# Re-timing of the gated-linear-attention (GLA) stages in the event list of the hybrid attention layer

A Trainium2 kernel in Tile, reviewed for correctness before it was run.

## The reference

~~~python
import math
import jax, jax.numpy as jnp
from jax import lax
import numpy as np
D_MODEL = 1024
BATCH = 1
SEQ = 1024
DEPTH = 1
D_MIX = D_MODEL
GLA_HEADS = 4
GLA_DV = D_MIX // 2 // GLA_HEADS
GLA_DK = GLA_DV // 2
GLA_LOWRANK = 16
GLA_TAU = 16.0
GLA_CHUNK = 64
SWA_HEADS = 8
SWA_KV_HEADS = 2
SWA_HD = (D_MIX - GLA_HEADS * GLA_DV) // SWA_HEADS
SWA_WINDOW = 128
D_FF = 2816
CONV_K = 3
EPS = 1e-6
GLA_Q = GLA_HEADS * GLA_DK
GLA_K = GLA_HEADS * GLA_DK
GLA_V = GLA_HEADS * GLA_DV
GLA_R = GLA_HEADS * GLA_DV
SWA_Q = SWA_HEADS * SWA_HD
SWA_K = SWA_KV_HEADS * SWA_HD
SWA_V = SWA_KV_HEADS * SWA_HD
SPLITS = (GLA_Q, GLA_K, GLA_V, GLA_R, GLA_LOWRANK, SWA_Q, SWA_K, SWA_V)
P_IN = sum(SPLITS)
kernel_name = "hymba_gla_swa_sink_convffn"
def alibi_slopes(n_heads):
    return np.array([2.0 ** (-8.0 * (h + 1) / n_heads) for h in range(n_heads)], dtype=np.float32)
def rms_norm(x, g):
    xf = x.astype(jnp.float32)
    y = xf * lax.rsqrt(jnp.mean(xf * xf, axis=-1, keepdims=True) + EPS)
    return (y * g.astype(jnp.float32)).astype(x.dtype)
def split_cols(z, sizes):
    idx = np.cumsum(sizes)[:-1].tolist()
    return jnp.split(z, idx, axis=-1)
def gla_chunked(q, k, v, log_a):
    B, L, H, dk = q.shape
    dv = v.shape[-1]
    C = GLA_CHUNK
    n = L // C
    def chunk(t):
        return t.astype(jnp.float32).reshape(B, n, C, H, t.shape[-1]).transpose(0, 3, 1, 2, 4)
    q, k, v, log_a = chunk(q), chunk(k), chunk(v), chunk(log_a)
    b = jnp.cumsum(log_a, axis=-2)
    b_last = b[..., -1:, :]
    qe = q * jnp.exp(b)
    ke = k * jnp.exp(-b)
    causal = jnp.tril(jnp.ones((C, C), dtype=bool))
    A = jnp.einsum('bhncd,bhnsd->bhncs', qe, ke)
    A = jnp.where(causal, A, 0.0)
    o_intra = jnp.einsum('bhncs,bhnsv->bhncv', A, v)
    kd = k * jnp.exp(b_last - b)
    chunk_state = jnp.einsum('bhncd,bhncv->bhndv', kd, v)
    decay = jnp.exp(b_last[..., 0, :])
    def step(S, inp):
        dec, cs = inp
        return S * dec[..., None] + cs, S
    S0 = jnp.zeros((B, H, dk, dv), jnp.float32)
    _, S_prev = lax.scan(step, S0, (jnp.moveaxis(decay, 2, 0), jnp.moveaxis(chunk_state, 2, 0)))
    S_prev = jnp.moveaxis(S_prev, 0, 2)
    o_inter = jnp.einsum('bhncd,bhndv->bhncv', qe, S_prev)
    o = o_intra + o_inter
    return o.transpose(0, 2, 3, 1, 4).reshape(B, L, H, dv)
def swa_sink_attention(q, k, v, sinks):
    B, L, Hq, hd = q.shape
    Hkv = k.shape[2]
    G = Hq // Hkv
    W = SWA_WINDOW
    nb = L // W
    qb = q.reshape(B, nb, W, Hkv, G, hd)
    kb = k.reshape(B, nb, W, Hkv, hd)
    vb = v.reshape(B, nb, W, Hkv, hd)
    pad = ((0, 0), (1, 0), (0, 0), (0, 0), (0, 0))
    kk = jnp.concatenate([jnp.pad(kb, pad)[:, :-1], kb], axis=2)
    vv = jnp.concatenate([jnp.pad(vb, pad)[:, :-1], vb], axis=2)
    s = jnp.einsum('bnqkgd,bnskd->bnkgqs', qb, kk,
                   preferred_element_type=jnp.float32) * (1.0 / math.sqrt(hd))
    i = jnp.arange(W)[:, None]
    j = jnp.arange(2 * W)[None, :]
    dist = (W + i - j).astype(jnp.float32)
    key_abs = (jnp.arange(nb)[:, None, None] - 1) * W + j[None]
    mask = (dist >= 0) & (dist < W) & (key_abs >= 0)
    slopes = jnp.asarray(alibi_slopes(Hq)).reshape(Hkv, G)
    s = s - slopes[:, :, None, None] * dist
    s = jnp.where(mask[None, :, None, None], s, -jnp.inf)
    sink = sinks.astype(jnp.float32).reshape(Hkv, G)[None, None, :, :, None, None]
    m = jnp.maximum(jnp.max(s, axis=-1, keepdims=True), sink)
    p = jnp.exp(s - m)
    denom = jnp.sum(p, axis=-1, keepdims=True) + jnp.exp(sink - m)
    p = p / denom
    o = jnp.einsum('bnkgqs,bnskd->bnqkgd', p, vv.astype(jnp.float32))
    return o.reshape(B, L, Hq * hd)
def causal_dwconv(u, w, b):
    K = w.shape[0]
    L = u.shape[1]
    up = jnp.pad(u, ((0, 0), (K - 1, 0), (0, 0)))
    out = up[:, 0:L] * w[0]
    for j in range(1, K):
        out = out + up[:, j:j + L] * w[j]
    return out + b
def hybrid_layer(x, mix_norm, w_in, w_alpha2, b_alpha, gla_norm, q_norm, k_norm, sinks,
                 w_out, ffn_norm, w_up, conv_w, conv_b, w_down):
    B, L, _ = x.shape
    dt = x.dtype
    h = rms_norm(x, mix_norm)
    z = h @ w_in
    gq, gk, gv, gr, glr, sq, sk, sv = split_cols(z, SPLITS)
    log_a = jax.nn.log_sigmoid((glr @ w_alpha2 + b_alpha).astype(jnp.float32)) / GLA_TAU
    gq = gq.reshape(B, L, GLA_HEADS, GLA_DK) * (GLA_DK ** -0.5)
    gk = gk.reshape(B, L, GLA_HEADS, GLA_DK)
    gv = gv.reshape(B, L, GLA_HEADS, GLA_DV)
    o_gla = gla_chunked(gq, gk, gv, log_a.reshape(B, L, GLA_HEADS, GLA_DK))
    o_gla = rms_norm(o_gla, gla_norm).reshape(B, L, GLA_V)
    o_gla = (o_gla * jax.nn.silu(gr.astype(jnp.float32))).astype(dt)
    sq = rms_norm(sq.reshape(B, L, SWA_HEADS, SWA_HD), q_norm)
    sk = rms_norm(sk.reshape(B, L, SWA_KV_HEADS, SWA_HD), k_norm)
    sv = sv.reshape(B, L, SWA_KV_HEADS, SWA_HD)
    o_swa = swa_sink_attention(sq, sk, sv, sinks).astype(dt)
    x = x + jnp.concatenate([o_gla, o_swa], axis=-1) @ w_out
    h2 = rms_norm(x, ffn_norm)
    u = causal_dwconv(h2 @ w_up, conv_w, conv_b)
    a, bval = jnp.split(u, 2, axis=-1)
    return x + (jax.nn.silu(a) * bval) @ w_down
def setup_inputs(seed: int = 0) -> dict:
    key = jax.random.key(seed)
    ks = jax.random.split(key, 16)
    f = jnp.float32
    def nrm(k, shape, scale):
        return jax.random.normal(k, shape, f) * scale
    return {
        "x": nrm(ks[0], (BATCH, SEQ, D_MODEL), 1.0),
        "mix_norm": 1.0 + nrm(ks[1], (DEPTH, D_MODEL), 0.02),
        "w_in": nrm(ks[2], (DEPTH, D_MODEL, P_IN), D_MODEL ** -0.5),
        "w_alpha2": nrm(ks[3], (DEPTH, GLA_LOWRANK, GLA_Q), GLA_LOWRANK ** -0.5),
        "b_alpha": nrm(ks[4], (DEPTH, GLA_Q), 0.1),
        "gla_norm": 1.0 + nrm(ks[5], (DEPTH, GLA_DV), 0.02),
        "q_norm": 1.0 + nrm(ks[6], (DEPTH, SWA_HD), 0.02),
        "k_norm": 1.0 + nrm(ks[7], (DEPTH, SWA_HD), 0.02),
        "sinks": nrm(ks[8], (DEPTH, SWA_HEADS), 0.5),
        "w_out": nrm(ks[9], (DEPTH, D_MIX, D_MODEL), (2.0 * D_MIX) ** -0.5),
        "ffn_norm": 1.0 + nrm(ks[10], (DEPTH, D_MODEL), 0.02),
        "w_up": nrm(ks[11], (DEPTH, D_MODEL, 2 * D_FF), D_MODEL ** -0.5),
        "conv_w": nrm(ks[12], (DEPTH, CONV_K, 2 * D_FF), CONV_K ** -0.5),
        "conv_b": nrm(ks[13], (DEPTH, 2 * D_FF), 0.02),
        "w_down": nrm(ks[14], (DEPTH, D_FF, D_MODEL), (2.0 * D_FF) ** -0.5),
    }
def reference(x, mix_norm, w_in, w_alpha2, b_alpha, gla_norm, q_norm, k_norm, sinks,
              w_out, ffn_norm, w_up, conv_w, conv_b, w_down):
    for l in range(DEPTH):
        x = hybrid_layer(x, mix_norm[l], w_in[l], w_alpha2[l], b_alpha[l], gla_norm[l],
                         q_norm[l], k_norm[l], sinks[l], w_out[l], ffn_norm[l], w_up[l],
                         conv_w[l], conv_b[l], w_down[l])
    return x
_drawn_inputs = setup_inputs
def setup_inputs(seed=0):
    import zlib
    import numpy as np
    out = dict(_drawn_inputs(seed))
    spreads = {}
    factors = {'mix_norm': 3.936,
     'b_alpha': 4.297,
     'gla_norm': 7.862,
     'q_norm': 8.0,
     'k_norm': 8.0,
     'sinks': 7.554,
     'ffn_norm': 5.391,
     'conv_b': 5.35}
    for name, (base, spread) in spreads.items():
        noise = np.random.default_rng([zlib.crc32(name.encode()), seed]).standard_normal(out[name].shape)
        drawn = base * np.exp(spread * noise) if base else spread * noise
        out[name] = __import__('jax').numpy.asarray(drawn.astype(out[name].dtype))
    for name, factor in factors.items():
        out[name] = (out[name] * factor).astype(out[name].dtype)
    return out
~~~

## The kernel before

This version gave wrong values:

~~~text
output 0 (1, 1024, 1024): relative error 2.412e-01 (under 2e-2 is asked for); farthest at (0, 770, 326): 48.61993408203125 for -38.09386444091797
~~~

~~~python
import math
from contextlib import ExitStack
import concourse.bass as bass
import concourse.tile as tile
from concourse import mybir
from concourse.masks import make_identity
from concourse._compat import with_exitstack
F32 = mybir.dt.float32
F32R = mybir.dt.float32r
I32 = mybir.dt.int32
AF = mybir.ActivationFunctionType
ALU = mybir.AluOpType
AX = mybir.AxisListType
PSUM = bass.MemoryType.PSUM
P = 128
T = 1024
D = 1024
NT = T // P
KD = D // P
DFF = 2816
NCH = DFF // P
HD = 64
EPS = 1e-6
NEG = -1.0e30
PASSES = ((0, 0), (0, 1), (1, 0))
@with_exitstack
def hymba_layer_kernel(ctx, tc, x, mix_norm, w_in, w_alpha2, b_alpha, gla_norm,
                       q_norm, k_norm, sinks, w_out, ffn_norm, w_up, conv_w,
                       conv_b, w_down, out):
    nc = tc.nc
    act, dve, pool, pe, sp = nc.scalar, nc.vector, nc.gpsimd, nc.tensor, nc.sync
    act.preload_act_table_set("natural_log_exp_and_others")
    x = x[0]
    w_in = w_in[0]
    w_out = w_out[0]
    w_up = w_up[0]
    w_down = w_down[0]
    out = out[0]
    base = ctx.enter_context(tc.tile_pool(name="base", bufs=1))
    ps2 = ctx.enter_context(tc.tile_pool(name="ps2", bufs=2, space=PSUM))
    ps1 = ctx.enter_context(tc.tile_pool(name="ps1", bufs=4, space=PSUM))
    def bank2(name):
        return ps2.tile([P, 1024], F32, tag="b2", name=name)
    def bank(name):
        return ps1.tile([P, 512], F32, tag="b", name=name)
    big = base.tile([P, NT, KD, 2, P], F32R, name="big")
    RAW_BUFS, W_BUFS = 3, 10
    def raw_tile(name):
        return base.tile([P, 1024], F32, tag="raw", name=name, bufs=RAW_BUFS)
    def w_tile(name, p=None, tag="w", bufs=W_BUFS):
        return (p or base).tile([P, 2, 512], F32R, tag=tag, name=name, bufs=bufs)
    def split(src, hi, lo, eng=None):
        act.copy(hi, src)
        (eng or pool).tensor_sub(lo, src, hi.bitcast(F32))
    ident = base.tile([P, P], F32, name="ident")
    make_identity(nc, ident)
    st = ExitStack()
    gl_q = st.enter_context(tc.tile_pool(name="gl_q", bufs=1, side="right"))
    sg = ExitStack()
    gl = sg.enter_context(tc.tile_pool(name="gl", bufs=1))
    sx = ExitStack()
    px = sx.enter_context(tc.tile_pool(name="px", bufs=1, side="right"))
    mixn = px.tile([P, D], F32, name="mixn")
    dist = gl.tile([P, 256], F32, name="dist")
    disti = gl.tile([P, 512], F32, tag="k2", name="disti", bufs=4)[:, 0:256].bitcast(I32)
    pool.iota(disti, pattern=[[1, 256]], base=-P, channel_multiplier=-1)
    pool.tensor_copy(dist, disti)
    pool.affine_select(out=dist, in_=dist, pattern=[[-1, 256]], compare_op=ALU.is_ge,
                       fill=NEG, base=P, channel_multiplier=1)
    pool.affine_select(out=dist, in_=dist, pattern=[[1, 256]], compare_op=ALU.is_ge,
                       fill=NEG, base=-1, channel_multiplier=-1)
    slope_n = gl.tile([P, 8], F32, name="slope_n")
    islope = gl.tile([P, 8], F32, name="islope")
    qscale = gl.tile([P, 8], F32, name="qscale")
    for h in range(8):
        pool.memset(slope_n[:, h:h + 1], -(2.0 ** -(h + 1)))
        pool.memset(islope[:, h:h + 1], 2.0 ** (h + 1))
        pool.memset(qscale[:, h:h + 1], 0.125 * 2.0 ** (h + 1))
    mhalf = base.tile([P, 8], F32, name="mhalf")
    pool.memset(mhalf, -0.5)
    def tri_block(dst_f, fill_base, cmp_upper):
        pool.memset(dst_f, 1.0)
        for c in range(2):
            v = dst_f[:, c * 64:(c + 1) * 64]
            if cmp_upper:
                pool.affine_select(out=v, in_=v, pattern=[[1, 64]], compare_op=ALU.is_ge,
                                   fill=0.0, base=c * 64, channel_multiplier=-1)
                if c == 1:
                    pool.affine_select(out=v, in_=v, pattern=[[0, 64]], compare_op=ALU.is_ge,
                                       fill=0.0, base=-64, channel_multiplier=1)
            else:
                pool.affine_select(out=v, in_=v, pattern=[[-1, 64]], compare_op=ALU.is_ge,
                                   fill=0.0, base=-c * 64 - 1, channel_multiplier=1)
                if c == 0:
                    pool.affine_select(out=v, in_=v, pattern=[[0, 64]], compare_op=ALU.is_ge,
                                       fill=0.0, base=63, channel_multiplier=-1)
    tri_f = gl.tile([P, 512], F32, tag="k2", name="tri_f", bufs=4)
    tri_a, tri_b = tri_f[:, 0:P], tri_f[:, P:2 * P]
    tri_block(tri_a, 0, True)
    tri_block(tri_b, 0, False)
    tri = gl.tile([P, 2, P], F32R, name="tri")
    dve.tensor_scalar(tri[:, 0], tri_a, 1.0 / 16.0, None, op0=ALU.mult)
    dve.tensor_scalar(tri[:, 1], tri_b, 1.0 / 16.0, None, op0=ALU.mult)
    amask = gl.tile([P, 2, 256], I32, name="amask")
    for i in range(4):
        pool.tensor_copy(amask[:, i // 2, (i % 2) * P:(i % 2 + 1) * P], tri_a)
    ind = gl.tile([P, 2], F32, name="ind")
    pool.memset(ind, 0.0)
    for c in range(2):
        pool.memset(ind[c * 64:(c + 1) * 64, c:c + 1], 1.0 / 16.0)
    def load_x(t):
        xt = px.tile([P, D], F32, tag="xt", name=f"xt_{t}", bufs=2)
        sp.dma_start(xt, x[t * P:(t + 1) * P, :])
        return xt
    def rms_scale(ss, n, w, name, p, tag, bufs=3):
        v = p.tile([P, w], F32, tag=tag + "v", name=name + "v", bufs=bufs)
        dve.tensor_scalar(v, ss, 1.0 / n, EPS, op0=ALU.mult, op1=ALU.add)
        r = p.tile([P, w], F32, tag=tag + "r", name=name + "r", bufs=bufs)
        pool.tensor_tensor(r, v, mhalf[:, :w], ALU.pow)
        return r
    def norm_to_big(t, src, gain, p, tag):
        h = p.tile([P, D], F32, tag=tag + "h", name=f"{tag}h_{t}", bufs=1)
        ss = p.tile([P, 1], F32, tag=tag + "ss", name=f"{tag}ss_{t}", bufs=2)
        act.activation(h, src, AF.Square, accum_out=ss)
        r = rms_scale(ss, D, 1, f"{tag}{t}", p, tag)
        dve.scalar_tensor_tensor(h, src, r[:, 0:1], gain, op0=ALU.mult, op1=ALU.mult)
        pt = bank2(f"{tag}pt_{t}")
        for k in range(KD):
            pe.transpose(pt[:, k * P:(k + 1) * P], h[:, k * P:(k + 1) * P], ident)
        ptv = pt.rearrange("p (k c) -> p k c", k=KD)
        act.copy(big[:, t, :, 0, :], ptv)
        dve.tensor_sub(big[:, t, :, 1, :], ptv, big[:, t, :, 0, :].bitcast(F32))
    def load_cols(c0, n, name, lo_eng=None):
        ws = []
        for k2 in range(KD // 2):
            raw = raw_tile(f"{name}raw{k2}")
            rv = raw[:, :2 * n].rearrange("p (a n) -> p a n", a=2)
            sp.dma_start(rv, w_in[k2 * 2 * P:(k2 + 1) * 2 * P, c0:c0 + n]
                         .rearrange("(a p) n -> p a n", p=P))
            for a in range(2):
                w = w_tile(f"{name}w{k2 * 2 + a}")
                eng = lo_eng if (lo_eng is not None and (k2 * 2 + a) % 2) else None
                split(rv[:, a, :], w[:, 0, :n], w[:, 1, :n], eng)
                ws.append(w)
        return ws
    def dense(t, ws, n, name):
        pb = bank(name)
        for k in range(KD):
            for i, (ra, rb) in enumerate(PASSES):
                pe.matmul(pb[:, :n], lhsT=big[:, t, k, ra, :], rhs=ws[k][:, rb, :n],
                          start=(k == 0 and i == 0), stop=(k == KD - 1 and i == 2))
        return pb
    qo = gl_q.tile([P, NT, 512], F32, name="qo")
    la = gl.tile([P, NT, 256], F32, name="la")
    kt = gl.tile([P, 2, T + P], F32R, name="kt")
    vv = gl.tile([P, NT, P], F32, name="vv")
    pool.memset(kt[:, :, 0:P].bitcast(F32), 0.0)
    sinkb = gl.tile([P, 8], F32, name="sinkb")
    sinks_s = gl.tile([P, 8], F32, name="sinks_s")
    qkn = gl.tile([P, 2], F32, name="qkn")
    wqk = gl.tile([P, 1], F32, name="wqk")
    wa = gl.tile([17, 256], F32, name="wa")
    glan = gl.tile([P, 1], F32, name="glan")
    def load_small():
        sp.dma_start(sinkb, sinks.partition_broadcast(P).rearrange("p o h -> p (o h)"))
        for g in range(2):
            sp.dma_start(qkn[g * 64:(g + 1) * 64, 0:1], q_norm.rearrange("o d -> d o"))
            sp.dma_start(qkn[g * 64:(g + 1) * 64, 1:2], k_norm.rearrange("o d -> d o"))
        sp.dma_start(glan, gla_norm.rearrange("o d -> d o"))
        sp.dma_start(wa[0:16, :], w_alpha2[0])
        sp.dma_start(wa[16:17, :], b_alpha)
        dve.tensor_mul(sinks_s, sinkb, islope)
        dve.tensor_mul(wqk, qkn[:, 0:1], qkn[:, 1:2])
    def k2_tile(name):
        return gl.tile([P, 512], F32, tag="k2", name=name, bufs=4)
    def k4_tile(name, dt=F32):
        return gl.tile([P, 1024], dt, tag="k4", name=name, bufs=5)
    def head_rms(ps_ap, nh, name):
        sq = k2_tile(name + "sq")
        act.activation(sq[:, :nh * HD], ps_ap, AF.Square)
        ss = gl.tile([P, 8], F32, tag="hss", name=name + "ss", bufs=3)
        dve.tensor_reduce(ss[:, :nh], sq[:, :nh * HD].rearrange("p (h d) -> p h d", d=HD),
                          op=ALU.add, axis=AX.X)
        return rms_scale(ss[:, :nh], HD, nh, name, gl, f"hr{nh}")
    def q_post(t, pb):
        r = head_rms(pb, 8, f"q{t}")
        rs = gl.tile([P, 8], F32, tag="rs", name=f"rs{t}", bufs=2)
        dve.tensor_mul(rs, r, qscale)
        dve.tensor_tensor(
            qo[:, t, :].rearrange("p (j g d) -> p g j d", j=4, g=2),
            pb.rearrange("p (g j d) -> p g j d", g=2, j=4),
            rs.rearrange("p (g j o) -> p g j o", g=2, o=1).broadcast_to((P, 2, 4, HD)),
            ALU.mult)
    def kvl_post(t, pb):
        r = head_rms(pb[:, 0:P], 2, f"k{t}")
        act.copy(vv[:, t, :], pb[:, P:2 * P])
        gn = gl.tile([P, 17], F32, tag="gn", name=f"gn{t}", bufs=2)
        pool.memset(gn[:, 16:17], 1.0)
        dve.tensor_copy(gn[:, 0:16], pb[:, 256:272])
        kn = gl.tile([P, P], F32, tag="kn", name=f"kn{t}", bufs=1)
        dve.tensor_tensor(kn.rearrange("p (g d) -> p g d", g=2),
                          pb[:, 0:P].rearrange("p (g d) -> p g d", g=2),
                          r.rearrange("p (g o) -> p g o", o=1).broadcast_to((P, 2, HD)),
                          ALU.mult)
        pt = bank(f"kpt{t}")
        pe.transpose(pt[:, 0:P], kn, ident)
        pe.transpose(pt[0:17, P:2 * P], gn, ident)
        c = (t + 1) * P
        act.activation(kt[:, 0, c:c + P], pt[:, 0:P], AF.Copy, scale=wqk)
        dve.scalar_tensor_tensor(kt[:, 1, c:c + P], pt[:, 0:P], wqk, kt[:, 0, c:c + P].bitcast(F32),
                                 op0=ALU.mult, op1=ALU.subtract)
        gt = gl.tile([17, P], F32, tag="gt", name=f"gt{t}", bufs=1)
        dve.tensor_copy(gt, pt[0:17, P:2 * P])
        pe.matmul(pt[:, 256:512], lhsT=gt, rhs=wa, start=True, stop=True)
        z = pt[:, 256:512]
        e = k2_tile(f"lae{t}")[:, 0:256]
        act.activation(e, z, AF.Abs)
        act.activation(e, e, AF.Exp, scale=-1.0)
        act.activation(e, e, AF.Ln, bias=1.0)
        dve.scalar_tensor_tensor(la[:, t, :], z, 0.0, e, op0=ALU.min, op1=ALU.subtract)
    qts, pts, smx = {}, {}, {}
    def swa_qt(t):
        pt = bank(f"qpt{t}")
        for j in range(4):
            pe.transpose(pt[:, j * P:(j + 1) * P], qo[:, t, j * P:(j + 1) * P], ident)
        q = k4_tile(f"qt{t}", F32R).rearrange("p (r c) -> p r c", r=2)
        act.copy(q[:, 0], pt)
        dve.tensor_sub(q[:, 1], pt, q[:, 0].bitcast(F32))
        qts[t] = q
    def swa_scores(t, g):
        q = qts[t]
        s0 = P if t == 0 else 0
        pb = bank2(f"sc{t}_{g}").rearrange("p (j s) -> p j s", j=4)
        rows = slice(g * 64, (g + 1) * 64)
        for j in range(4):
            for i, (ra, rb) in enumerate(PASSES):
                pe.matmul(pb[:, j, :], lhsT=q[rows, ra, j * P:(j + 1) * P],
                          rhs=kt[rows, rb, t * P:t * P + 256], start=(i == 0), stop=(i == 2))
        if g == 0:
            smx[t] = [gl.tile([P, 8], F32, tag=f"sm{i}", name=f"sm{i}_{t}", bufs=2) for i in range(4)]
        mx, nm, den, es = smx[t]
        pr = k4_tile(f"pr{t}_{g}").rearrange("p (j s) -> p j s", j=4)
        for j in range(4):
            h = g * 4 + j
            dve.tensor_tensor_reduce(pr[:, j, s0:], pb[:, j, s0:], dist[:, s0:], 1.0,
                                     sinks_s[:, h:h + 1], ALU.add, ALU.max, mx[:, h:h + 1])
        hs = slice(g * 4, g * 4 + 4)
        dve.tensor_mul(nm[:, hs], mx[:, hs], slope_n[:, hs])
        for j in range(4):
            h = g * 4 + j
            act.activation(pr[:, j, s0:], pr[:, j, s0:], AF.Exp, bias=nm[:, h:h + 1],
                           scale=2.0 ** -(h + 1), accum_out=den[:, h:h + 1])
        dve.tensor_add(es[:, hs], sinkb[:, hs], nm[:, hs])
        act.activation(es[:, hs], es[:, hs], AF.Exp)
        dve.tensor_add(den[:, hs], den[:, hs], es[:, hs])
        dve.reciprocal(den[:, hs], den[:, hs])
        n = 256 - s0
        pool.tensor_tensor(pr[:, :, s0:], pr[:, :, s0:],
                           den[:, hs].rearrange("p (j o) -> p j o", o=1).broadcast_to((P, 4, n)),
                           ALU.mult)
        pts[t, g] = pr
    def swa_pt(t, g):
        pr = pts[t, g]
        pb = bank2(f"ppt{t}_{g}").rearrange("p (b c) -> p b c", b=2)
        b0 = 1 if t == 0 else 0
        for b in range(b0, 2):
            for j in range(4):
                pe.transpose(pb[:, b, j * P:(j + 1) * P], pr[:, j, b * P:(b + 1) * P], ident)
        pt = k4_tile(f"pt{t}_{g}").rearrange("p (b c) -> p b c", b=2)
        if g == 0:
            act.copy(pt[:, b0:], pb[:, b0:])
        else:
            dve.tensor_copy(pt[:, b0:], pb[:, b0:])
        pts[t, g] = pt
    def swa_pv(t):
        pb = bank(f"pv{t}")
        b0 = 1 if t == 0 else 0
        for b in range(b0, 2):
            for g in range(2):
                pe.matmul(pb[g * 64:(g + 1) * 64, :], lhsT=vv[:, t - 1 + b, g * 64:(g + 1) * 64],
                          rhs=pts[t, g][:, b, :], start=(b == b0), stop=(b == 1))
        act.copy(qo[:, t, :], pb)
    NS = 3
    s_st = [gl.tile([P, 2, 256], F32, name=f"s_st{i}") for i in range(NS)]
    kdz = [gl.tile([P, 2, 256], F32, name=f"kdz{i}") for i in range(2)]
    asb = [gl.tile([P, 2, 256], F32, name=f"asb{i}") for i in range(2)]
    for s in s_st + kdz + asb:
        pool.memset(s, 0.0)
    gdec, gex, gqk, gqt, vg = {}, {}, {}, {}, [None]
    def gla_exp(t):
        lh = k2_tile(f"lh{t}").bitcast(F32R).rearrange("p (r c) -> p r c", r=2)
        dve.tensor_copy(lh[:, 0], la[:, t, :])
        pool.tensor_sub(lh[:, 1], la[:, t, :], lh[:, 0].bitcast(F32))
        pb = bank(f"bd{t}")
        for w in range(2):
            for r in range(2):
                pe.matmul(pb[:, w * 256:(w + 1) * 256], lhsT=tri[:, w, :], rhs=lh[:, r, :],
                          start=(r == 0), stop=(r == 1))
        ex = gl.tile([P, 3, 256], F32, tag="ex", name=f"ex{t}", bufs=1)
        act.activation(ex[:, 0], pb[:, 0:256], AF.Exp)
        act.activation(ex[:, 1], pb[:, 0:256], AF.Exp, scale=-1.0)
        act.activation(ex[:, 2], pb[:, 256:512], AF.Exp)
        gex[t] = ex
        pd = bank(f"dec{t}")
        for pr in range(2):
            pe.matmul(pd[:, pr * 2:pr * 2 + 2], lhsT=la[:, t, pr * P:(pr + 1) * P], rhs=ind,
                      start=True, stop=True)
        dc = gl.tile([P, 4], F32, tag="dec", name=f"dec{t}", bufs=2)
        act.activation(dc, pd[:, 0:4], AF.Exp)
        gdec[t] = dc
    def gla_qk(t, pb):
        ex = gex[t]
        kz = kdz[t % 2]
        qk = k2_tile(f"qk{t}")
        dve.scalar_tensor_tensor(qk[:, 0:256], pb[:, 0:256], 0.125, ex[:, 0], op0=ALU.mult, op1=ALU.mult)
        dve.tensor_mul(qk[:, 256:512], pb[:, 256:512], ex[:, 1])
        for c in range(2):
            r = slice(c * 64, (c + 1) * 64)
            dve.tensor_mul(kz[r, c, :], pb[r, 256:512], ex[r, 2])
        gqk[t] = qk
    def gla_tr(t):
        qk = gqk[t]
        pb = bank(f"gt{t}")
        for i in range(4):
            pe.transpose(pb[:, i * P:(i + 1) * P], qk[:, i * P:(i + 1) * P], ident)
        qt = k2_tile(f"gqt{t}").rearrange("p (i c) -> p i c", i=4)
        act.copy(qt, pb.rearrange("p (i c) -> p i c", i=4))
        gqt[t] = qt
    def gla_state(t):
        kz, v, dc = kdz[t % 2], vg[0][:, t, :], gdec[t]
        pb = bank(f"cs{t}")
        for c in range(2):
            for h in range(4):
                pr, lo = h // 2, h % 2
                pe.matmul(pb[lo * 64:(lo + 1) * 64, (c * 2 + pr) * P:(c * 2 + pr + 1) * P],
                          lhsT=kz[:, c, h * 64:(h + 1) * 64], rhs=v[:, h * P:(h + 1) * P],
                          start=True, stop=True)
        for c in range(2):
            n = 2 * t + c
            so, sn = s_st[n % NS], s_st[(n + 1) % NS]
            if n == 2 * NT - 1:
                break
            for h in range(4):
                pr, lo = h // 2, h % 2
                r = slice(lo * 64, (lo + 1) * 64)
                cs = slice(lo * P, (lo + 1) * P)
                dve.scalar_tensor_tensor(
                    sn[r, pr, cs], so[r, pr, cs], dc[r, pr * 2 + c:pr * 2 + c + 1],
                    pb[r, (c * 2 + pr) * P:(c * 2 + pr + 1) * P], op0=ALU.mult, op1=ALU.add)
    def gla_a(t):
        qt = gqt[t]
        pb = bank2(f"ga{t}").rearrange("p (e c) -> p e c", e=2)
        for pr in range(2):
            for lo in range(2):
                r = slice(lo * 64, (lo + 1) * 64)
                pe.matmul(pb[:, lo, pr * P:(pr + 1) * P], lhsT=qt[r, 2 + pr, :], rhs=qt[r, pr, :],
                          start=True, stop=True)
        dve.copy_predicated(asb[t % 2], amask, pb[:, :, 0:256])
    def gla_o(t):
        qt, a, v = gqt[t], asb[t % 2], vg[0][:, t, :]
        pb = bank(f"go{t}")
        for h in range(4):
            pr, lo = h // 2, h % 2
            pe.matmul(pb[:, h * P:(h + 1) * P], lhsT=a[:, lo, pr * P:(pr + 1) * P],
                      rhs=v[:, h * P:(h + 1) * P], start=(h == 0), stop=False)
        for pr in range(2):
            for c in range(2):
                pe.matmul(pb[c * 64:(c + 1) * 64, pr * 256:(pr + 1) * 256],
                          lhsT=qt[:, pr, c * 64:(c + 1) * 64], rhs=s_st[(2 * t + c) % NS][:, pr, :],
                          start=False, stop=(pr == 1))
        sq = k2_tile(f"gsq{t}")
        act.activation(sq, pb, AF.Square)
        ss = gl.tile([P, 4], F32, tag="gss", name=f"gss{t}", bufs=2)
        dve.tensor_reduce(ss, sq.rearrange("p (h d) -> p h d", d=P), op=ALU.add, axis=AX.X)
        r = rms_scale(ss, P, 4, f"g{t}", gl, "gr")
        dve.tensor_tensor(v.rearrange("p (h d) -> p h d", h=4), pb.rearrange("p (h d) -> p h d", h=4),
                          r.rearrange("p (h o) -> p h o", o=1).broadcast_to((P, 4, P)), ALU.mult)
    def gate(t, pb):
        gs = k2_tile(f"gs{t}")
        act.activation(gs, pb, AF.Silu)
        pool.tensor_mul(gs, gs, vg[0][:, t, :])
        return gs
    def gate_tr(t, gs):
        pb = bank(f"ogt{t}")
        for h in range(4):
            pe.transpose(pb[:, h * P:(h + 1) * P], gs[:, h * P:(h + 1) * P], ident)
        pv = pb.rearrange("p (h c) -> p h c", h=4)
        hi, lo = big[:, t, 0:4, 0, :], big[:, t, 0:4, 1, :]
        act.activation(hi, pv, AF.Copy, scale=glan)
        dve.scalar_tensor_tensor(lo, pv, glan, hi.bitcast(F32), op0=ALU.mult, op1=ALU.subtract)
        src = qo[:, t, :].rearrange("p (j c) -> p j c", j=4)
        hi, lo = big[:, t, 4:8, 0, :], big[:, t, 4:8, 1, :]
        split(src, hi, lo)
    xts = {0: load_x(0)}
    sp.dma_start(mixn, mix_norm.partition_broadcast(P).rearrange("p o d -> p (o d)"))
    xts[1] = load_x(1)
    blocks = {}
    CQ, CK, CV, CR, CSQ, CSK = 0, 256, 512, 1024, 1552, 2064
    def load_b0():
        ws = []
        for k2 in range(KD // 2):
            raw = raw_tile(f"b0raw{k2}")
            rv = raw[:, :2 * 272].rearrange("p (a n) -> p a n", a=2)
            rows = w_in[k2 * 2 * P:(k2 + 1) * 2 * P, :].rearrange("(a p) n -> p a n", p=P)
            sp.dma_start(rv[:, :, 0:256], rows[:, :, 2064:2320])
            sp.dma_start(rv[:, :, 256:272], rows[:, :, 1536:1552])
            for a in range(2):
                w = w_tile(f"b0w{k2 * 2 + a}")
                split(rv[:, a, :], w[:, 0, :272], w[:, 1, :272])
                ws.append(w)
        return ws
    ev = []
    def at(time, f, *a):
        ev.append((time, len(ev), f, a))
    psb = {}
    def unit_q(t):
        q_post(t, dense(t, blocks["q"], 512, f"dq{t}"))
    def unit_k(t):
        kvl_post(t, dense(t, blocks["k"], 272, f"dk{t}"))
    def unit_v(t):
        pb = dense(t, blocks["v"], 512, f"dv{t}")
        act.copy(vg[0][:, t, :], pb)
    def unit_g(t):
        gla_qk(t, dense(t, blocks["g"], 512, f"dg{t}"))
    def unit_r(t):
        psb["r", t] = gate(t, dense(t, blocks["r"], 512, f"dr{t}"))
    def norm1(t):
        norm_to_big(t, xts.pop(t), mixn, px, "n1")
        if t + 2 < NT:
            xts[t + 2] = load_x(t + 2)
    def open_vg():
        sx.close()
        pv = st.enter_context(tc.tile_pool(name="pvg", bufs=1, side="right"))
        vg[0] = pv.tile([P, NT, 512], F32, name="vg")
    def setblk(name, f, *a):
        def g():
            blocks[name] = f(*a)
        return g
    at(-1.0, norm1, 0)
    at(-0.9, setblk("q", load_cols, CSQ, 512, "bq", dve))
    at(-0.8, load_small)
    for t in range(NT):
        if t:
            at(t - 0.5, norm1, t)
        at(t, unit_q, t)
        at(8 + t, unit_k, t)
        at(16 + t, unit_v, t)
        at(24 + t, unit_g, t)
        at(32 + t, unit_r, t)
    at(7.1, setblk("k", load_b0))
    at(7.2, open_vg)
    at(15.1, setblk("v", load_cols, CV, 512, "bv"))
    at(23.1, setblk("g", load_cols, CQ, 512, "bg"))
    at(31.1, setblk("r", load_cols, CR, 512, "br"))
    for t in range(NT):
        s = 10.5 + 2.25 * t
        at(s, swa_qt, t)
        at(s + 1.0, swa_scores, t, 0)
        at(s + 1.5, swa_scores, t, 1)
        at(s + 2.5, swa_pt, t, 0)
        at(s + 3.0, swa_pt, t, 1)
        at(s + 4.0, swa_pv, t)
        s = 24 + 1.25 * t
        at(24 + t - 0.6, gla_exp, t)
        at(24 + t + 0.9 if t == 0 else s + 0.9, gla_tr, t)
        at(s + 1.0, gla_state, t)
        at(s + 1.1, gla_a, t)
        at(s + 2.1, gla_o, t)
        at(33.5 + t if t < 4 else 34.5 + t, lambda tt=t: gate_tr(tt, psb.pop(("r", tt))))
    for _, _, f, a in sorted(ev, key=lambda e: e[:2]):
        f(*a)
    sg.close()
    fp = ctx.enter_context(tc.tile_pool(name="fp", bufs=1))
    acc = [fp.tile([P, D], F32, name=f"acc{t}") for t in range(NT)]
    sn = ExitStack()
    pn = sn.enter_context(tc.tile_pool(name="pn", bufs=1))
    ffn = pn.tile([P, D], F32, name="ffn")
    sp.dma_start(ffn, ffn_norm.partition_broadcast(P).rearrange("p o d -> p (o d)"))
    for half in range(2):
        ws = []
        cs = slice(half * 512, half * 512 + 512)
        for c2 in range(4):
            raw = raw_tile(f"wo{half}_{c2}").rearrange("p (a n) -> p a n", a=2)
            if c2 < 2:
                sp.dma_start(raw, w_out[c2 * 256:(c2 + 1) * 256, cs].rearrange("(a p) n -> p a n", p=P))
            else:
                j0 = (c2 - 2) * 2
                for g in range(2):
                    r0 = 512 + (g * 4 + j0) * 64
                    sp.dma_start(raw[g * 64:(g + 1) * 64], w_out[r0:r0 + 128, cs]
                                 .rearrange("(a p) n -> p a n", p=64))
            for a in range(2):
                w = w_tile(f"wow{half}_{c2 * 2 + a}")
                split(raw[:, a, :], w[:, 0], w[:, 1])
                ws.append(w)
        for t in range(NT):
            if half == 0:
                sp.dma_start(acc[t], x[t * P:(t + 1) * P, :])
            pb = dense(t, ws, 512, f"do{half}_{t}")
            dve.tensor_add(acc[t][:, cs], acc[t][:, cs], pb)
            if half == 1:
                norm_to_big(t, acc[t], ffn, pn, "n2")
    sn.close()
    st.close()
    ff = ctx.enter_context(tc.tile_pool(name="ff", bufs=1))
    cc = ff.tile([P, 4, 44], F32, name="cc")
    cr = ff.tile([44, 4, P], F32, name="cr")
    sp.dma_start(cr[:, 0:3, :], conv_w[0].rearrange("j (c p) -> c j p", p=P))
    sp.dma_start(cr[:, 3, :], conv_b[0].rearrange("(c p) -> c p", p=P))
    pcc = bank("pcc")
    for i in range(4):
        pe.transpose(pcc[:, i * 44:(i + 1) * 44], cr[:, i, :], ident[:44, :44])
    dve.tensor_copy(cc, pcc[:, 0:176].rearrange("p (a b) -> p a b", a=4))
    gtiles = {}
    def load_up(g):
        res = {}
        for s in range(2):
            for kh in range(2):
                raw = raw_tile(f"up{g}_{s}_{kh}").rearrange("p (k n) -> p k n", k=4)
                c0 = s * DFF + g * 256
                sp.dma_start(raw, w_up[kh * 512:(kh + 1) * 512, c0:c0 + 256]
                             .rearrange("(k p) n -> p k n", p=P))
                for l in range(2):
                    w = w_tile(f"upw{g}_{s}_{kh}_{l}")
                    wv = w.rearrange("p r (k n) -> p r k n", k=4)
                    split(raw[:, :, l * P:(l + 1) * P], wv[:, 0], wv[:, 1])
                    res[s, l, kh] = wv
        return res
    def load_down(g):
        res = {}
        for l in range(2):
            raw = raw_tile(f"dn{g}_{l}")
            r0 = (g * 2 + l) * P
            sp.dma_start(raw, w_down[r0:r0 + P, :])
            for hf in range(2):
                w = w_tile(f"dnw{g}_{l}_{hf}", ff, "wd", 5)
                split(raw[:, hf * 512:(hf + 1) * 512], w[:, 0], w[:, 1])
                res[l, hf] = w
        return res
    def up_half(pb, w, l, s, hf):
        for k in range(KD):
            for i, (ra, rb) in enumerate(PASSES):
                pe.matmul(pb[:, hf * 512:(hf + 1) * 512],
                          lhsT=w[s, l, k // 4][:, ra, k % 4, :],
                          rhs=big[:, hf * 4:(hf + 1) * 4, k, rb, :],
                          start=(k == 0 and i == 0), stop=(k == KD - 1 and i == 2))
    def conv(pb, s, ch, name):
        ci = s * NCH + ch
        u = ff.tile([P, T], F32, tag="u", name=name, bufs=3)
        act.activation(u, pb, AF.Identity, bias=cc[:, 3, ci:ci + 1], scale=cc[:, 2, ci:ci + 1])
        dve.scalar_tensor_tensor(u[:, 1:], pb[:, :T - 1], cc[:, 1, ci:ci + 1], u[:, 1:],
                                 op0=ALU.mult, op1=ALU.add)
        dve.scalar_tensor_tensor(u[:, 2:], pb[:, :T - 2], cc[:, 0, ci:ci + 1], u[:, 2:],
                                 op0=ALU.mult, op1=ALU.add)
        return u
    def up(g, l, w):
        ch = g * 2 + l
        pa = bank2(f"ua{ch}")
        pb = bank2(f"ub{ch}")
        if ch == 0:
            for hf in range(2):
                up_half(pa, w, l, 0, hf)
                up_half(pb, w, l, 1, hf)
        else:
            for s, p in ((0, pa), (1, pb)):
                for hf in range(2):
                    up_half(p, w, l, s, hf)
        ua = conv(pa, 0, ch, f"cua{ch}")
        act.activation(ua, ua, AF.Silu)
        ub = conv(pb, 1, ch, f"cub{ch}")
        dve.tensor_mul(ub, ua, ub)
        gt = ff.tile([P, 2, T], F32R, tag="g", name=f"g{ch}", bufs=4)
        act.copy(gt[:, 0], ub)
        dve.tensor_sub(gt[:, 1], ub, gt[:, 0].bitcast(F32))
        gtiles[ch] = gt
    NG = NCH // 2
    def down(g, w):
        for t in range(NT):
            for hf in range(2):
                pb = bank(f"dn{g}_{t}_{hf}")
                n = 0
                for l in range(2):
                    for ra, rb in PASSES:
                        pe.matmul(pb, lhsT=gtiles[g * 2 + l][:, ra, t * P:(t + 1) * P],
                                  rhs=w[l, hf][:, rb, :], start=(n == 0), stop=(n == 5))
                        n += 1
                cs = slice(hf * 512, hf * 512 + 512)
                dve.tensor_add(acc[t][:, cs], acc[t][:, cs], pb)
                if g == NG - 1:
                    sp.dma_start(out[t * P:(t + 1) * P, cs], acc[t][:, cs])
    wu = load_up(0)
    wd = {}
    for g in range(NG):
        up(g, 0, wu)
        up(g, 1, wu)
        wd[g] = load_down(g)
        if g + 1 < NG:
            wu = load_up(g + 1)
        if g > 0:
            down(g - 1, wd.pop(g - 1))
    down(NG - 1, wd.pop(NG - 1))
_INS = ['x', 'mix_norm', 'w_in', 'w_alpha2', 'b_alpha', 'gla_norm', 'q_norm', 'k_norm', 'sinks',
        'w_out', 'ffn_norm', 'w_up', 'conv_w', 'conv_b', 'w_down']
_OUTS = [((1, 1024, 1024), 'float32')]
def kernel(**inputs):
    import numpy as _np
    import concourse.bacc as _bacc
    import concourse.tile as _tile
    from concourse import mybir as _mybir
    from concourse.bass_utils import run_bass_kernel_spmd as _run
    nc = _bacc.Bacc("TRN2", target_bir_lowering=False, num_devices=1, dynamic_dma_scratch_size=1024)
    arrays, args = {}, []
    for name in _INS:
        a = _np.ascontiguousarray(inputs[name])
        arrays[f"in_{name}_dram"] = a
        args.append(nc.dram_tensor(f"in_{name}_dram", a.shape, _mybir.dt.from_np(a.dtype), kind="ExternalInput").ap())
    for i, (shape, dtype) in enumerate(_OUTS):
        dt = _mybir.dt.from_np(_np.dtype(dtype))
        args.append(nc.dram_tensor(f"out_{i}_dram", shape, dt, kind="ExternalOutput").ap())
    with _tile.TileContext(nc) as tc:
        hymba_layer_kernel(tc, *args)
    r = _run(nc, [arrays], core_ids=[0])
    got = tuple(r.results[0][f"out_{i}_dram"] for i in range(len(_OUTS)))
    return got[0]
~~~

## The change

The layer is emitted from a list of events sorted by a nominal time, so that GLA stages, sliding-window attention and the projection matmuls interleave. The change moves the GLA stages of tile t onto the same one-unit pitch as the projection `unit_g(t)` that feeds them, instead of a pitch of 1.25. `gla_o` is placed at `s + 1.95`, just ahead of the next tile's state update. The hand-rotated buffers `kdz`, `asb` and `s_st` should then stay in step with their producers.

~~~diff
--- before.py
+++ after.py
@@ -459,14 +459,14 @@
         at(s + 1.5, swa_scores, t, 1)
         at(s + 2.5, swa_pt, t, 0)
         at(s + 3.0, swa_pt, t, 1)
         at(s + 4.0, swa_pv, t)
-        s = 24 + 1.25 * t
+        s = 24 + t
         at(24 + t - 0.6, gla_exp, t)
         at(24 + t + 0.9 if t == 0 else s + 0.9, gla_tr, t)
         at(s + 1.0, gla_state, t)
         at(s + 1.1, gla_a, t)
-        at(s + 2.1, gla_o, t)
+        at(s + 1.95, gla_o, t)
         at(33.5 + t if t < 4 else 34.5 + t, lambda tt=t: gate_tr(tt, psb.pop(("r", tt))))
     for _, _, f, a in sorted(ev, key=lambda e: e[:2]):
         f(*a)
     sg.close()
~~~

## The check

The check is the build for the chip, then a run in the instruction-level simulator with its race detector on. The run must end, and the outputs must be finite and agree with the reference within bounds. The ways it can end:

A. it passes
B. a data race: two accesses to the same memory (SBUF, PSUM or DRAM) that nothing orders, a PSUM bank conflict among them
C. a semaphore race: a wait that different increments can meet, or an increment or clear that is not ordered with a wait and can change what the wait sees
D. deadlock or hang: instructions wait on each other for ever, whether the build finds the cycle, the simulator stops, or the run times out
E. NaN or inf turns up in an output or on the way
F. wrong values: finite, but they differ from the reference by more than the check allows
G. a read of memory that was never written or still holds another tile's data, or an access out of bounds
H. the build refuses the kernel: no space, an operand or instruction that the hardware rules do not allow, or a check of the builder such as low-precision accumulation
I. the chip stops the program with an error

## The review, before the run

Tile orders accesses according to the order in which the code emits them. The hand-indexed buffers `kdz`, `asb`, `s_st` and `vg` are therefore right only if the sorted event order is right. Ties fall to insertion order, since the sort key is `e[:2]`.

New times for tile t:
- `gla_exp` 23.4+t
- `unit_g` 24+t
- `gla_tr` 24.9+t
- `gla_state` 25+t
- `gla_a` 25.1+t
- `gla_o` 25.95+t

**`kdz[t % 2]`** is written by `gla_qk(t)` at 24+t and read by `gla_state(t)`. It is written again by `gla_qk(t+2)` at 26+t.
- Old pitch: `gla_state(4)` stood at 30.0, tied with `unit_g(6)`, which was inserted earlier and so ran first. `gla_state(5)` at 31.25 followed `unit_g(7)` at 31. Both read the keys of tile t+2. States from chunk 9 on were wrong, which fits the reported worst token 770 (chunk 12).
- New pitch: among the writers of `kdz`, `gla_state(t)` at 25+t ties only with `unit_g(t+1)`, which writes the other buffer. It precedes `unit_g(t+2)` by a whole unit for every t.

**`s_st`, NS = 3**, is the place that deserves the least trust. `gla_o(t)` reads slots 2t and 2t+1 mod 3. `gla_state(t+1)` writes 2t+3 and 2t+4 mod 3, which are the same two slots. So `gla_o(t)` must come before `gla_state(t+1)`: 25.95+t against 26+t. The margin is 0.05, and no rounding closes it. Leaving 2.1 on the new pitch would have broken this.
- First trips: `gla_state(0)` fills slots 1 and 2, `gla_o(0)` reads 0 and 1, and `gla_state(1)` then fills 0 and 1.
- Last trip: `gla_state(7)` fills slot 0 from slot 2 and breaks at n = 15. `gla_o(7)` reads 2 and 0.

**`asb[t % 2]`**: `gla_a(t)` at 25.1+t, `gla_o(t)` at 25.95+t, next writer at 27.1+t. Safe. Positions outside `amask` keep their initial zeros.

**`vg`**: `gla_o(t)` overwrites `vg[0][:, t, :]` after `gla_state(t)` and its own matmuls have read it. `gate(t)` reads it at 32+t, and the tightest case is t = 0, 25.95 against 32. `gla_o(7)` at 32.95 precedes `unit_r(7)` at 39.

**Slots**
- `ex`, bufs=1: last read at 24+t, next write at 24.4+t.
- `dec`, bufs=2: `dec(t)` is last read at 25+t, and `dec(t+2)` is first written at 25.4+t.
- `k2`, bufs=4: the GLA peak is `gqt(t)`, `qk(t+1)` and either `lh(t+2)` or `gqt(t+1)`, three tiles. `gsq(t)` comes after `qk(t+1)` is finished. From time 32, `gs` adds at most one while GLA runs. The later gate tail (`gs4`–`gs6`, then `gs7` after `gate_tr(4)`) also stays within four.
- `k4`, `w`, `raw` and `wd` keep their earlier emission pattern, which built and ran.
- PSUM tiles are obtained and drained inside one event each, so the new order adds no circular wait.

**PSUM flags**: `gla_o` sets start only at h == 0. By the Trainium skill's "PSUM — Partial Sum Buffer", that clears the whole bank on the quadrants written. The other heads therefore overwrite first, and the inter-chunk matmuls accumulate. `gla_state` groups are single matmuls in disjoint quadrants or columns. All of this is unchanged.

**Layout and numerics re-read**
- Column offsets 0/256/512/1024/1536/1552/2064 match `SPLITS`.
- `tri` gives the in-chunk prefix sum and strict suffix sum, scaled by 1/16.
- Decay comes from `ind`, with head rows matching `dc[r, pr*2+c]`.
- Scores are scaled by the inverse slope, and the exponential multiplies it back.
- The sink joins both the max and the denominator.
- `w_out` rows for chunks 4–7 match the (g, d) partition order.
- The convolution taps match the reference.
- Three hi/lo passes keep the sharp softmax accurate despite the 8x q and k gains.
- `kt` padding, `kdz`, `asb` and `s_st` are all zeroed before use.

**Residual risk**: a second value error hidden behind the earlier 0.24, or a scheduling effect of the new order. The old failure is fully explained by `kdz`, and nothing else found reads the wrong generation.

Chances: A 92%, B 1%, C 0.5%, D 1.5%, E 0.5%, F 3.5%, G 0.5%, H 0.4%, I 0.1%.

Forecast: A

## The result

The version passed the check.

## Why

The event list is sorted by `e[:2]`, which is time and then insertion order. Instructions are emitted in that order, and the hand-indexed buffers `kdz`, `asb`, `s_st` and `vg` get their access order from it. A late reader of such a buffer is still ordered against the writer, but it sees the wrong generation. That shows up as wrong values and not as a race, and wrong values are what the earlier version reported.

**`kdz[t % 2]`** decides the case.
- With `s = 24 + 1.25 * t`, `gla_state(t)` stood at 25 + 1.25t. The next writer of its buffer, `unit_g(t + 2)`, stands at 26 + t.
- At t = 4 both are 30.0. `unit_g` was put in the list earlier, so it ran first and the state update used tile 6's keys. At t = 5 the times are 31.25 and 31, so tile 7's keys were used.
- The carried state is then wrong from chunk 9, token 576, onward. The worst token reported, 770, lies in chunk 12.
- With `s = 24 + t` the reader is at 25 + t and the writer at 26 + t on every trip. The tie at 25 + t is with `unit_g(t + 1)`, which writes the other buffer.

**`s_st`** has three slots. `gla_o(t)` reads slots 2t and 2t + 1 mod 3. `gla_state(t + 1)` writes 2t + 3 and 2t + 4 mod 3, which are the same two. (For t = 6 it writes only the first, because of the `break`.) `at(s + 1.95, gla_o, t)` gives 25.95 + t against 26 + t. Keeping `s + 2.1` on the new pitch would put the reader behind the writer. `gla_o(0)` to `gla_o(6)` would then read states three chunks too late (`gla_o(6)` for its first chunk alone). That variant was not run.

**`asb[t % 2]`** is read by `gla_o(t)` at 25.95 + t and written again by `gla_a(t + 2)` at 27.1 + t. **`vg`** is overwritten in `gla_o(t)` after its own reads and after `gla_state(t)`. It is read by `gate(t)` at 32 + t.

**Pool tiles** behave differently. At the old pitch, `gla_exp(4)` at 27.4 asked for a third `dec` tile while `gla_state(2)` at 27.5 had yet to read the first of the three, with `bufs=2`. A pool slot is handed over only after its readers, so the third tile could not overwrite what `gla_state(2)` had yet to read. That run also ended, so the wait for the slot closed no cycle. At the new pitch `dec(t)` is last read at 25 + t and `dec(t + 2)` is first written at 25.4 + t.

The two lines of the change turned a relative error of 2.412e-01 into a pass, so the cause lies in the GLA timing. Of the hand-rotated buffers, only `kdz` crosses at the old pitch. No printed run isolates it, for instance with a third `kdz` buffer at the old pitch. The pass also does not say how far below the bound the remaining error lies.

## On a chip

No run on a chip is shown. A chip run would still have to confirm the numbers. The order among the hand-rotated buffers is fixed by the code and does not depend on the simulator's timing.

## The review in hindsight

The forecast was right. The deciding step was to write out the new time of each stage as a function of t and compare reader with next writer for each hand-indexed buffer, ties included. "`gla_state(4)` stood at 30.0, tied with `unit_g(6)`, which was inserted earlier and so ran first" explains the earlier failure from the code. Going on to `s_st` showed that the second changed line is needed once the pitch is shortened.

There is one small slip. For `vg` the review says "the tightest case is t = 0, 25.95 against 32". At the new pitch the distance is 6.05 for every t, so no trip is tighter than another. The conclusion stands.

The review also passed over the `dec` overlap at the old pitch. It would have shown, from a version that ran to its end, how a pool tile differs from a buffer indexed by hand.

## What to carry to other kernels

When stages are emitted from a sorted list of times, write each stage's time as a formula in the trip number and compare the last reader with the next writer of every buffer rotated by `% n`, on all trips. Two different pitches drift, so a gap that is safe on the first trips can close on a later one, and with this sort key a tie falls to insertion order. When one pitch is changed, recheck every buffer that hangs on it: here the pitch that cures `kdz` would break `s_st` if the offset of `gla_o` stayed. A read that is ordered but of the wrong generation appeared as wrong values, not as a race.
